# A change to a kernel

A Trainium2 kernel in Tile for eight cores. Each change is traced through the code before it is run; then its result is given, and at the end why.

## The reference

~~~python
import jax, jax.numpy as jnp
from jax import lax
import numpy as np
D_MODEL = 1024
BATCH = 1
SEQ = 1024
DEPTH = 1
GLA_HEADS = 4
GLA_V = D_MODEL // 2
GLA_DV = GLA_V // GLA_HEADS
GLA_DK = GLA_DV // 2
GLA_QK = GLA_HEADS * GLA_DK
GLA_GATE_RANK = 16
GLA_GATE_NORMALIZER = 16.0
HGRN_HEADS = 4
HGRN_V = D_MODEL - GLA_V
HGRN_DV = HGRN_V // HGRN_HEADS
HGRN_DK = 128
HGRN_K = HGRN_HEADS * HGRN_DK
MIX_WIDTH = GLA_V + HGRN_V
CHUNK = 64
D_FF = 4 * D_MODEL
N_MOD = 6
EPS = 1e-6
IN_SPLITS = (GLA_QK, GLA_QK, GLA_V, GLA_GATE_RANK, GLA_V,
             HGRN_K, HGRN_K, HGRN_V, HGRN_V)
IN_WIDTH = sum(IN_SPLITS)
IN_OFFSETS = [int(o) for o in np.cumsum(IN_SPLITS)[:-1]]
kernel_name = "hymba_style_gla_hgrn2_adaln_layer"
def rms_norm(x, gain=None):
    xf = x.astype(jnp.float32)
    y = xf * lax.rsqrt(jnp.mean(xf * xf, axis=-1, keepdims=True) + EPS)
    if gain is not None:
        y = y * gain.astype(jnp.float32)
    return y.astype(x.dtype)
def modulate(h, shift, scale):
    return h * (1.0 + scale[:, None, :]) + shift[:, None, :]
def split_heads(t, n_heads):
    b, s, w = t.shape
    return t.reshape(b, s, n_heads, w // n_heads).transpose(0, 2, 1, 3)
def merge_heads(t):
    b, h, s, d = t.shape
    return t.transpose(0, 2, 1, 3).reshape(b, s, h * d)
def chunk_gated_linear_attention(q, k, v, log_a, chunk):
    b, h, s, dk = q.shape
    dv = v.shape[-1]
    n = s // chunk
    q = q.reshape(b, h, n, chunk, dk)
    k = k.reshape(b, h, n, chunk, dk)
    v = v.reshape(b, h, n, chunk, dv)
    cum = jnp.cumsum(log_a.reshape(b, h, n, chunk, dk), axis=3)
    cum_mid = cum[:, :, :, chunk // 2 - 1:chunk // 2, :]
    cum_last = cum[:, :, :, chunk - 1:chunk, :]
    q_rel = q * jnp.exp(cum - cum_mid)
    k_rel = k * jnp.exp(cum_mid - cum)
    causal = jnp.tril(jnp.ones((chunk, chunk), dtype=bool))
    scores = jnp.where(causal, jnp.einsum('bhncd,bhnsd->bhncs', q_rel, k_rel), 0.0)
    o_intra = jnp.einsum('bhncs,bhnse->bhnce', scores, v)
    k_to_end = k * jnp.exp(cum_last - cum)
    chunk_update = jnp.einsum('bhncd,bhnce->bhnde', k_to_end, v)
    chunk_decay = jnp.exp(cum_last[:, :, :, 0, :])
    def step(state, inp):
        decay, update = inp
        return decay[..., None] * state + update, state
    state0 = jnp.zeros((b, h, dk, dv), dtype=q.dtype)
    _, states_prev = lax.scan(step, state0,
                              (jnp.moveaxis(chunk_decay, 2, 0), jnp.moveaxis(chunk_update, 2, 0)))
    states_prev = jnp.moveaxis(states_prev, 0, 2)
    o_inter = jnp.einsum('bhncd,bhnde->bhnce', q * jnp.exp(cum), states_prev)
    return (o_intra + o_inter).reshape(b, h, s, dv)
def hybrid_mixer(h, layer, w_in, gla_gate_w2, gla_gate_b2, gla_norm_g,
                 hgrn_lb_logits, hgrn_norm_g, w_out):
    f32 = jnp.float32
    proj = h @ w_in
    gq, gk, gv, g_lr, g_gate, hq, hf, hi, h_gate = jnp.split(proj, IN_OFFSETS, axis=-1)
    gate_logits = (g_lr @ gla_gate_w2 + gla_gate_b2).astype(f32)
    log_a_gla = jax.nn.log_sigmoid(gate_logits) / GLA_GATE_NORMALIZER
    o_gla = chunk_gated_linear_attention(
        split_heads(gq.astype(f32), GLA_HEADS) * (GLA_DK ** -0.5),
        split_heads(gk.astype(f32), GLA_HEADS),
        split_heads(gv.astype(f32), GLA_HEADS),
        split_heads(log_a_gla, GLA_HEADS), CHUNK)
    o_gla = merge_heads(rms_norm(o_gla, gla_norm_g)).astype(h.dtype) * jax.nn.silu(g_gate)
    lb = jnp.cumsum(jax.nn.softmax(hgrn_lb_logits.astype(f32), axis=0), axis=0)[layer]
    forget = lb + (1.0 - lb) * jax.nn.sigmoid(hf.astype(f32))
    o_hgrn = chunk_gated_linear_attention(
        split_heads(jax.nn.silu(hq.astype(f32)), HGRN_HEADS),
        split_heads(1.0 - forget, HGRN_HEADS),
        split_heads(hi.astype(f32), HGRN_HEADS),
        split_heads(jnp.log(forget), HGRN_HEADS), CHUNK)
    o_hgrn = merge_heads(rms_norm(o_hgrn, hgrn_norm_g)).astype(h.dtype) * jax.nn.silu(h_gate)
    return jnp.concatenate([o_gla, o_hgrn], axis=-1) @ w_out
def setup_float32(seed: int = 0) -> dict:
    key = jax.random.key(0)
    ks = jax.random.split(key, 14)
    nrm = jax.random.normal
    f32 = jnp.float32
    return {
        "x": nrm(ks[0], (BATCH, SEQ, D_MODEL), f32),
        "c": nrm(ks[1], (BATCH, D_MODEL), f32),
        "w_ada": nrm(ks[2], (DEPTH, D_MODEL, N_MOD * D_MODEL), f32) * (D_MODEL ** -0.5),
        "b_ada": nrm(ks[3], (DEPTH, N_MOD * D_MODEL), f32) * 0.02,
        "w_in": nrm(ks[4], (DEPTH, D_MODEL, IN_WIDTH), f32) * (D_MODEL ** -0.5),
        "gla_gate_w2": nrm(ks[5], (DEPTH, GLA_GATE_RANK, GLA_QK), f32) * (GLA_GATE_RANK ** -0.5),
        "gla_gate_b2": nrm(ks[6], (DEPTH, GLA_QK), f32) * 0.02,
        "gla_norm_g": 1.0 + 0.02 * nrm(ks[7], (DEPTH, GLA_DV), f32),
        "hgrn_lb_logits": nrm(ks[8], (DEPTH + 1, HGRN_K), f32) * 0.1,
        "hgrn_norm_g": 1.0 + 0.02 * nrm(ks[9], (DEPTH, HGRN_DV), f32),
        "w_out": nrm(ks[10], (DEPTH, MIX_WIDTH, D_MODEL), f32) * (MIX_WIDTH ** -0.5),
        "w_mlp1": nrm(ks[11], (DEPTH, D_MODEL, D_FF), f32) * (D_MODEL ** -0.5),
        "w_mlp2": nrm(ks[12], (DEPTH, D_FF, D_MODEL), f32) * (D_FF ** -0.5),
        "final_norm_g": 1.0 + 0.02 * nrm(ks[13], (D_MODEL,), f32),
    }
def reference_float32(x, c, w_ada, b_ada, w_in, gla_gate_w2, gla_gate_b2, gla_norm_g,
              hgrn_lb_logits, hgrn_norm_g, w_out, w_mlp1, w_mlp2, final_norm_g):
    cond = jax.nn.silu(c)
    for layer in range(DEPTH):
        mod = cond @ w_ada[layer] + b_ada[layer]
        shift1, scale1, gate1, shift2, scale2, gate2 = jnp.split(mod, N_MOD, axis=-1)
        h = modulate(rms_norm(x), shift1, scale1)
        y = hybrid_mixer(h, layer, w_in[layer], gla_gate_w2[layer], gla_gate_b2[layer],
                         gla_norm_g[layer], hgrn_lb_logits, hgrn_norm_g[layer], w_out[layer])
        x = x + gate1[:, None, :] * y
        h = modulate(rms_norm(x), shift2, scale2)
        y = jnp.square(jax.nn.relu(h @ w_mlp1[layer])) @ w_mlp2[layer]
        x = x + gate2[:, None, :] * y
    return rms_norm(x, final_norm_g)
_drawn_inputs = setup_float32
def setup_float32(seed=0):
    import zlib
    import numpy as np
    out = dict(_drawn_inputs(seed))
    spreads = {}
    factors = {'gla_gate_b2': 8.0,
     'gla_norm_g': 8.0,
     'hgrn_lb_logits': 8.0,
     'hgrn_norm_g': 8.0,
     'final_norm_g': 2.838}
    for name, (base, spread) in spreads.items():
        noise = np.random.default_rng([zlib.crc32(name.encode()), seed]).standard_normal(out[name].shape)
        drawn = base * np.exp(spread * noise) if base else spread * noise
        out[name] = __import__('jax').numpy.asarray(drawn.astype(out[name].dtype))
    for name, factor in factors.items():
        out[name] = (out[name] * factor).astype(out[name].dtype)
    return out
def setup_inputs():
    return {k: jnp.asarray(v).astype(jnp.bfloat16) for k, v in setup_float32(0).items()}
def reference(**inputs):
    out = reference_float32(**{k: v.astype(jnp.float32) for k, v in inputs.items()})
    return jax.tree.map(lambda v: v.astype(jnp.bfloat16), out)
~~~

## The kernel

This version passes the check below. Parts that the changes do not touch are left out, as marked.

~~~python
import ml_dtypes
import numpy as np
import concourse.bass as bass
import concourse.tile as tile
from concourse import mybir
from concourse.expressions import smax, smin
from concourse.libnrt import get_dma_mask_from_physical, logical_to_physical_core_id
from concourse.replica_groups import PhysicalAddress
from contextlib import ExitStack
F32 = mybir.dt.float32
BF16 = mybir.dt.bfloat16
ACT = mybir.ActivationFunctionType
ALU = mybir.AluOpType
AX = mybir.AxisListType
ENG = mybir.EngineType
ALL = ("core_a", "core_b", "hbm")
GROUPS = [list(range(8))]
EPS = 1e-6
def input_shard_spec():
    return {
        "c": (None, ALL),
        "w_ada": (None, ALL, None),
    }
def _core_table():
    tab = np.zeros((8, 128, 8), np.float32)
    for r in range(8):
        h = float(r >= 4)
        g = 1.0 - h
        tab[r, :, 0] = h
        tab[r, :, 1] = g
        tab[r, :, 3] = -h
        tab[r, :, 4] = np.log(1.0 if h else 0.25)
        tab[r, :, 6] = 1.0 if h else 1.0 / 16.0
        tab[r, :, 7] = -tab[r, :, 6]
    return tab
def kernel(tc, ins, outs):
# ... lines 37 to 44 left out
        mask_np[s, s % 64:] = 1.0
    cst_np = np.concatenate([np.eye(128, dtype=np.float32), mask_np], axis=1).astype(ml_dtypes.bfloat16)
    cst_d = nc.inline_tensor(cst_np, name="cst")
    pid = nc.partition_id(engines=[ENG.SP, ENG.Activation, ENG.Pool])
    mx = smax(pid - 4, 0)
    g = smin(smax(pid - 3, 0), 1)
    hd = pid - g * 4
    odd = pid % 2
    def at(v, hi):
        return nc.s_assert_within(v, 0, hi)
    with ExitStack() as st:
        per = st.enter_context(tc.tile_pool(name="per", bufs=1))
        psA = st.enter_context(tc.tile_pool(name="psA", bufs=1, space=bass.MemoryType.PSUM))
        early = per
        def bank(nm, tag, dt=F32):
            return psA.tile([128, 512 if dt == F32 else 1024], dt, name=nm, tag=tag)
        def ptile(sh, dt, nm, **kw):
            return per.tile(list(sh), dt, name=nm, **kw)
        mg0 = ptile([128, 8, 16], F32, "mg0")
        mg1 = ptile([128, 8, 32], F32, "mg1")
        mT = [ptile([128, 8, 64], BF16, f"mT{h}") for h in range(2)]
        h2x = [ptile([128, 2, 8, 64], BF16, f"h2x{h}") for h in range(2)]
        prx = [ptile([128, 8, 64], F32, f"prx{h}") for h in range(2)]
        xT = [[ptile([128, 8, 4, 64], BF16, f"xT{h}{b}") for b in range(2)] for h in range(2)]
        every = [ptile([128, 8, 512], BF16, f"every{h}") for h in range(2)]
        ones = ptile([128, 128], BF16, "ones")
        nc.vector.memset(ones[:], 1.0)
        nc.vector.memset(every[0][:], 0.0)
        nc.vector.memset(every[1][:, 0:2, :], 0.0)
        ms = ExitStack()
        ms.enter_context(tc.manual_schedule(engines={ENG.PE, ENG.Activation, ENG.DVE, ENG.SP, ENG.Pool}))
        tab = ptile([128, 8], F32, "tab")
        nc.gpsimd.dma_start(out=tab[:], in_=core_tab[bass.ds(pid, 1), :, :].rearrange("o p f -> (o p) f"))
        w2t = ptile([128, 128], BF16, "w2t")
        lrT = ptile([128, 8, 128], BF16, "lrT")
        b2t = ptile([1, 128], BF16, "b2t")
        nc.gpsimd.memset(w2t[:], 0.0)
        nc.gpsimd.memset(b2t[:], 0.0)
        nc.gpsimd.memset(lrT[:], 0.0)
        nc.gpsimd.dma_start(out=w2t[0:16, 0:64], in_=w2g[0, :, bass.ds(at(hd * 64, 192), 64)])
        nc.gpsimd.dma_start(out=b2t[:, 0:64], in_=b2g[:, bass.ds(at(hd * 64, 192), 64)])
        bada_t = ptile([48, 128], BF16, "bada_t")
        nc.gpsimd.dma_start(out=bada_t[:], in_=b_ada[0, :].rearrange("(j p) -> j p", p=128))
        cx = ExitStack()
        cc = cx.enter_context(tc.collective(
            replica_groups=GROUPS, shared_outs=[mg0[:], mg1[:], mT[0][:], mT[1][:], *(t[:] for p in xT for t in p),
                                               *(t[:, 1] for t in h2x), *(t[:] for t in prx), *(e[:] for e in every)], sems=14))
        big = []
        def after(i, j, why):
            tc.add_manual_dep(
                i.ins, j.ins.name,
                mybir.DependencyInfo(mybir.DependencyClass.Sync, mybir.DependencyReason.DATA), reason=why)
        def load(dst, src, depth=3):
            i = nc.sync.dma_start(out=dst, in_=src)
            big.append(i)
            if len(big) > depth:
                after(i, big[-1 - depth], "limit the loads in flight")
            return i
        def wcols(off, n):
            return w_in[0, :, bass.ds(at(off, 3600 - n), n)].rearrange("(k p) f -> p k f", p=128)
        xo = ptile([128, 1024], BF16, "xo")
        nc.sync.dma_start(out=xo[0:64, :], in_=x[0, bass.ds(at(pid * 64, 448), 64), :])
        nc.scalar.dma_start(out=xo[64:128, :], in_=x[0, bass.ds(at(pid * 64 + 512, 960), 64), :])
        c_t = ptile([128, 1], BF16, "c_t")
        nc.sync.dma_start(out=c_t[:], in_=c[0, :].rearrange("(p o) -> p o", o=1))
        wa0 = ptile([128, 2048], BF16, "wa0", tag="wa0")
        cst = ptile([128, 192], BF16, "cst")
        nc.sync.dma_start(out=cst[:], in_=cst_d[:, :])
        ident, mask = cst[:, 0:128], cst[:, 128:192]
        wlr = ptile([128, 8, 16], BF16, "wlr")
        nc.sync.dma_start(out=wlr[:], in_=w_in[0, :, 1024:1040].rearrange("(k p) f -> p k f", p=128))
        nc.sync.dma_start(out=wa0[:], in_=w_ada[0, :, 0:2048])
        wz = ptile([128, 8, 128], BF16, "wz")
        wq = ptile([128, 8, 128], BF16, "wq")
        wv = ptile([128, 8, 128], BF16, "wv")
        wg = ptile([128, 8, 128], BF16, "wg")
        nc.sync.dma_start(out=wz[:], in_=wcols(pid * 128 + 1552, 128))
        lbl = ptile([128, 2], BF16, "lbl")
        ng = ptile([128, 2], BF16, "ng")
        for i in range(2):
            nc.sync.dma_start(
                out=lbl[:, i:i + 1],
                in_=ins["hgrn_lb_logits"][i, bass.ds(at(hd * 128, 384), 128)].rearrange("(p o) -> p o", o=1))
        nc.sync.dma_start(out=ng[:, 0:1], in_=ins["gla_norm_g"][0, :].rearrange("(p o) -> p o", o=1))
        nc.sync.dma_start(out=ng[:, 1:2], in_=ins["hgrn_norm_g"][0, :].rearrange("(p o) -> p o", o=1))
        flagH, flagG = tab[:, 0:1], tab[:, 1:2]
        ones1 = ptile([1, 512], BF16, "ones1")
        nc.vector.memset(ones1[:], 1.0)
        epsc = ptile([128, 1], F32, "epsc")
        nc.vector.memset(epsc[:], EPS)
        scz = []
        for h in range(2):
# ... lines 137 to 146 left out
        nc.vector.tensor_tensor(xr[:], xs[:, 0:1], xs[:, 1:2], ALU.add)
        nc.scalar.activation(ct[:], c_t[:], ACT.Exp, scale=-1.0)
        nc.vector.tensor_scalar(ct[:], ct[:], 1.0, None, op0=ALU.add)
        nc.vector.reciprocal(ct[:], ct[:])
        cs = ptile([128, 1], BF16, "cs")
        nc.vector.tensor_tensor(cs[:], c_t[:], ct[:], ALU.mult)
        nc.scalar.activation(xr[:], xr[:], ACT.Ln, scale=1.0 / 1024, bias=epsc[:])
        nc.scalar.activation(xr[:], xr[:], ACT.Exp, scale=-0.5)
        xn = ptile([128, 1024], BF16, "xn")
        nc.vector.tensor_scalar(xn[:], xo[:], xr[:], None, op0=ALU.mult)
        def dummies(n):
            wm = bank(f"wm{len(warmed)}", "p2")
            warmed.append(n)
            for i in range(n):
                nc.tensor.matmul(wm[:, 0:128], ones[:], ones[:], start=True, stop=True)
        warmed = []
        dummies(40)
        pslr = bank("pslr", "p3", BF16)
        plv = pslr[:].rearrange("p (k c) -> p k c", k=8)
        for k in range(8):
            nc.tensor.transpose(plv[0:16, k, :], wlr[:, k, :], ident)
        nc.scalar.copy(lrT[0:16], plv[0:16])
        dummies(4)
        pst = bank("pst", "p0", BF16)
        ptv = pst[:].rearrange("p (k c) -> p k c", k=8)
        for k in range(8):
            nc.tensor.transpose(ptv[:, k, :], xn[:, k * 128:(k + 1) * 128], ident)
        xnT = [ptile([128, 8, 64], BF16, f"xnT{h}") for h in range(2)]
        nc.vector.tensor_copy(xnT[0][:], ptv[:, :, 0:64])
        psm = bank("psm", "p4")
        for j in range(16):
            nc.tensor.matmul(psm[:, j:j + 1], wa0[:, j * 128:(j + 1) * 128], cs[:], start=True, stop=True)
        mp0 = ptile([128, 16], F32, "mp0")
        mp_i = nc.vector.tensor_copy(mp0[:], psm[:, 0:16])
        nc.vector.tensor_scalar(w2t[:], w2t[:], flagG, None, op0=ALU.mult)
        inc = cc.remote_dma_broadcast_einops(mg0[:], mp0[:], remote_sem=cc.sems[0], repeat="R p f -> S p R f")
        cc.wait_inc(cc.sems[0], inc, acquire=[mg0[:]])
        def x_send(h):
            for b in range(2):
                inc = cc.remote_dma_broadcast_einops(
                    xT[h][b][:].rearrange("p r k c -> p r (k c)"), xnT[h][:, b * 4:b * 4 + 4, :].rearrange("p k c -> p (k c)"),
                    remote_sem=cc.sems[4 + 2 * h + b], repeat="R p f -> S p R f")
                cc.wait_inc(cc.sems[4 + 2 * h + b], inc, acquire=[xT[h][b][:]])
        x_send(0)
        psb = bank("psb", "p5", BF16)
        nc.tensor.transpose(psb[:, 0:48], bada_t[:], ident[0:48, 0:48])
        bad = ptile([128, 48], F32, "bad")
        nc.vector.tensor_copy(bad[:], psb[:, 0:48])
# ... lines 195 to 198 left out
        for hh in range(2):
            psz = bank(f"psz{hh}", f"p{6 + hh}")
            dummies(2 * hh)
            pzv = psz[:].rearrange("p (k c) -> p k c", k=4)
            for k in range(4):
                nc.tensor.matmul(pzv[:, k, :], lrT[:, hh * 4 + k, :], w2t[:], start=(k == 0), stop=False)
            nc.tensor.matmul(psz[:], identH[:], wz[:, hh * 4:hh * 4 + 4, :].rearrange("p k c -> p (k c)"), start=False, stop=True)
            nc.scalar.copy(wze[:, hh * 4:hh * 4 + 4, :], pzv)
# ... lines 207 to 217 left out
        def wqcols(off):
            return wcols(pid * 64 + mx * 64 + off, 64)
# ... lines 220 to 224 left out
        grow = ptile([128, 512], BF16, "grow")
# ... lines 226 to 238 left out
        def x_mod(h, b, on_pool=()):
            for i in range(4):
                k = b * 4 + i
                d = xm[h][b][:, i, :].rearrange("p (r c) -> p r c", r=8)
                if i == 3:
                    nc.scalar.activation(d, xT[h][b][:, :, i, :], ACT.Identity, scale=mod0[:, 8 + k:9 + k], bias=mod0[:, k:k + 1])
                else:
                    eng = nc.gpsimd if i in on_pool else nc.vector
                    eng.tensor_scalar(d, xT[h][b][:, :, i, :], mod0[:, 8 + k:9 + k], mod0[:, k:k + 1], op0=ALU.mult, op1=ALU.add)
        k4 = ptile([128, 8], F32, "k4")
        lb, ck, ab, nck, gain = (k4[:, i:i + 1] for i in range(5))
        def consts():
            lf32 = ptile([128, 2], F32, "lf32")
            nc.vector.tensor_copy(lf32[:], lbl[:])
            lm = ptile([128, 1], F32, "lm")
            nc.vector.tensor_tensor(lm[:], lf32[:, 0:1], lf32[:, 1:2], ALU.max)
            nc.vector.tensor_scalar(lf32[:], lf32[:], lm[:], None, op0=ALU.subtract)
            nc.scalar.activation(lf32[:], lf32[:], ACT.Exp)
            gf = ptile([128, 2], F32, "gf")
            nc.vector.tensor_copy(gf[:], ng[:])
            nc.vector.tensor_tensor(gf[:, 0:1], gf[:, 0:1], flagG, ALU.mult)
            nc.vector.scalar_tensor_tensor(gain, gf[:, 1:2], flagH, gf[:, 0:1], ALU.mult, ALU.add)
            ls = ptile([128, 1], F32, "ls")
            nc.vector.tensor_tensor(ls[:], lf32[:, 0:1], lf32[:, 1:2], ALU.add)
            nc.vector.reciprocal(ls[:], ls[:])
            nc.vector.scalar_tensor_tensor(lb, lf32[:, 0:1], ls[:], flagH, ALU.mult, ALU.mult)
            nc.vector.scalar_tensor_tensor(ck, lf32[:, 1:2], ls[:], flagH, ALU.mult, ALU.mult)
            nc.vector.tensor_tensor(ab, lb, flagG, ALU.add)
            nc.vector.tensor_scalar(nck, ck, -1.0, None, op0=ALU.mult)
        zp, qp, gp, vp = [None] * 2, [None] * 2, [None] * 2, [None] * 2
        def proj(w, h, nm, tag, bias=None, at=None):
            ps = bank(f"ps_{nm}{h}", tag)
            for k in range(8):
                nc.tensor.matmul(ps[:], w[:, k, :], xm[h][k // 4][:, k % 4, :], start=(k == 0), stop=(k == 7 and bias is None))
                if at is not None and k in at:
                    at[k]()
            if bias is not None:
                nc.tensor.matmul(ps[:], bias[:], ones1[:], start=False, stop=True)
            return ps
        def proj_v(h, rows, tag):
            if rows[0] == 0:
                vp[h] = bank(f"vp{h}", tag)
            for r in rows:
                for k in range(8):
                    nc.tensor.matmul(vp[h][:, r * 128:(r + 1) * 128], xm[h][k // 4][:, k % 4, r * 128:(r + 1) * 128], wv[:, k, :], start=(k == 0), stop=(k == 7))
        def sb(nm, h, dt=BF16, sh=(128, 512)):
            return ptile(sh, dt, f"{nm}{h}")
        SG, W, WG, LF, CUM, EP, EM, RHO, QR, KR, KT, V, U = ([None, None] for _ in range(13))
        mids = ptile([128, 17], F32, "mids")
        def z_a(h):
            SG[h] = sb("sg", h, F32)
            W[h] = sb("w", h, F32)
            nc.scalar.activation(SG[h][:], zp[h][:], ACT.Abs)
            nc.scalar.activation(SG[h][:], SG[h][:], ACT.Exp, scale=-1.0)
            nc.scalar.activation(SG[h][:], SG[h][:], ACT.Ln, bias=1.0)
        def z_w(h):
            nc.vector.scalar_tensor_tensor(W[h][:], zp[h][:], 0.0, SG[h][:], ALU.min, ALU.subtract)
        def z_b(h):
            LF[h] = sb("lf", h, F32)
            nc.scalar.activation(SG[h][:], W[h][:], ACT.Exp)
            nc.scalar.activation(LF[h][:], SG[h][:], ACT.Ln, scale=ck, bias=ab)
        def z_wg(h):
            WG[h] = sb("wgt", h, F32)
            nc.vector.tensor_scalar(WG[h][:], W[h][:], flagG, None, op0=ALU.mult)
        def z_scan(h):
            CUM[h] = sb("cum", h, F32)
            init = 0.0 if h == 0 else CUM[0][:, 511:512]
            nc.vector.tensor_tensor_scan(CUM[h][:], LF[h][:], WG[h][:], init, ALU.add, ALU.add)
            cv = CUM[h][:].rearrange("p (n c) -> p n c", c=64)
            mid = cv[:, :, 31:32]
            nc.vector.tensor_tensor(LF[h][:].rearrange("p (n c) -> p n c", c=64), cv, mid.to_broadcast([128, 8, 64]), ALU.subtract)
            nc.gpsimd.tensor_copy(mids[:, 1 + h * 8:9 + h * 8].unsqueeze(2), mid)
            RHO[h] = sb("rho", h, F32, (128, 8))
            lo = 1 - h
            nc.gpsimd.tensor_tensor(RHO[h][:, lo:8], mids[:, 1 + h * 8 + lo:9 + h * 8], mids[:, h * 8 + lo:8 + h * 8], ALU.subtract)
        def z_em(h):
            EM[h] = sb("em", h)
            nc.scalar.activation(EM[h][:], LF[h][:], ACT.Exp, scale=tab[:, 7:8])
            lo = 1 - h
            nc.scalar.activation(RHO[h][:, lo:8], RHO[h][:, lo:8], ACT.Exp, scale=tab[:, 6:7])
        def z_ep(h):
            EP[h] = sb("ep", h)
            nc.scalar.activation(EP[h][:], LF[h][:], ACT.Exp, scale=tab[:, 6:7], bias=tab[:, 4:5])
        def k_ts(h):
            KR[h] = sb("kr", h)
            nc.gpsimd.tensor_scalar(KR[h][:], SG[h][:], nck, ck, op0=ALU.mult, op1=ALU.add)
        def k_a(h):
            nc.vector.scalar_tensor_tensor(KR[h][0:64, :], qp[h][64:128, :], tab[0:64, 1:2], KR[h][0:64, :], ALU.mult, ALU.add)
        def sigm(dst, src, scale):
            t = ptile([128, 512], F32, f"sgm_{dst.tensor.name}", tag="sgm", bufs=2)
            nc.scalar.activation(t[:], src, ACT.Exp, scale=scale)
            def rest():
                nc.scalar.activation(t[:], t[:], ACT.Ln, bias=1.0)
                nc.scalar.activation(dst, t[:], ACT.Exp, scale=-1.0)
            return rest
        def q_act(h):
            QR[h] = sb("qr", h)
            return sigm(QR[h][:], qp[h][:], tab[:, 3:4])
        def q_pre(h):
            nc.vector.tensor_tensor(QR[h][:], QR[h][:], qp[h][:], ALU.mult)
        def k_fin(h):
            nc.vector.tensor_tensor(KR[h][:], KR[h][:], EM[h][:], ALU.mult)
        def q_fin(h):
            nc.vector.tensor_tensor(QR[h][:], QR[h][:], EP[h][:], ALU.mult)
        def v_evac(h, eng):
            V[h] = sb("v", h, BF16, (128, 4, 128))
            eng(V[h][:], vp[h][:].rearrange("p (r c) -> p r c", c=128))
        def g_act(h):
            U[h] = sb("u", h)
            sigm(U[h][:], gp[h][:], -1.0)()
        def g_mul(h):
            nc.vector.tensor_tensor(U[h][:], U[h][:], gp[h][:], ALU.mult)
        ktv = [None, None]
        def kt_pe(h):
            ktp = bank(f"ktp{h}", ("p2", "p6")[h], BF16)
            ktv[h] = ktp[:, 0:512].rearrange("p (r c) -> p r c", c=128)
            for r in range(4):
                nc.tensor.transpose(ktv[h][:, r, :], KR[h][:, r * 128:(r + 1) * 128], ident)
        def kt_ev(h, eng):
            KT[h] = sb("kt", h, BF16, (128, 4, 128))
            eng(KT[h][:], ktv[h])
        scv = [None, None]
        def sc_pe(h):
            scp = bank(f"scp{h}", f"p{6 + h}")
            scv[h] = scp[:, 0:256].rearrange("p (r c) -> p r c", c=64)
            for n in range(8):
                lo = (n % 2) * 64
                nc.tensor.matmul(scv[h][lo:lo + 64, n // 2, :], KR[h][:, n * 64:n * 64 + 64], QR[h][:, n * 64:n * 64 + 64], start=True, stop=True)
        def sc_ev(h):
            for lo in (0, 64):
                nc.vector.tensor_tensor(scz[h][lo:lo + 64, :, lo:lo + 64], scv[h][lo:lo + 64], mask[lo:lo + 64].unsqueeze(1).to_broadcast([64, 4, 64]), ALU.mult)
        up = [None, None]
        def u_pe(h):
            up[h] = []
            for par in range(2):
                lo = par * 64
                ub = bank(f"up{h}{par}", (("p4", "p0"), ("p5", "p0"))[h][par])
                uv = ub[:].rearrange("p (r c) -> p r c", c=128)
                for i in range(4):
                    nc.tensor.matmul(uv[:, i, :], KT[h][lo:lo + 64, i, :], V[h][lo:lo + 64, i, :], start=True, stop=True)
                up[h].append(uv)
        op = [None, None]
        Q = [None]
        TT = [[None] * 8, [None] * 8]
        def chain(h, fill):
            for n in range(8):
                u = up[h][n % 2][:, n // 2, :]
                Qn = ptile([128, 128], F32, f"Q{h}{n}", tag="Q", bufs=6)
                if h == 0 and n == 0:
                    nc.vector.tensor_copy(Qn[:], u)
                else:
                    T = ptile([128, 128], BF16, f"T{h}{n}", tag="T", bufs=8)
                    last = h == 1 and n == 7
                    if not last:
                        nc.vector.scalar_tensor_tensor(Qn[:], Q[0], RHO[h][:, n:n + 1], u, ALU.mult, ALU.add)
                    if n % 2 == 0 or n == 7:
                        nc.vector.tensor_scalar(T[:], Q[0], RHO[h][:, n:n + 1], None, op0=ALU.mult)
                    else:
                        nc.gpsimd.tensor_scalar(T[:], Q[0], RHO[h][:, n:n + 1], None, op0=ALU.mult)
                    TT[h][n] = T
                Q[0] = Qn[:]
                if n in fill:
                    fill[n]()
        def intra(h):
            op[h] = bank(f"op{h}", ("p2", "p4")[h])
            for i in range(4):
                nc.tensor.matmul(op[h][:, i * 128:i * 128 + 128], V[h][:, i, :], scz[h][:, i, :], start=(i == 0), stop=False)
        def inter(h):
            for n in range(8):
                if TT[h][n] is not None:
                    nc.tensor.matmul(op[h][:, n * 64:n * 64 + 64], TT[h][n][:], QR[h][:, n * 64:n * 64 + 64], start=False, stop=(n == 7))
        SQ = [None, None]
        def norm_a(h):
            SQ[h] = sb("sq", h)
            nc.scalar.activation(SQ[h][:], op[h][:], ACT.Square)
        def norm_u(h):
            nc.vector.scalar_tensor_tensor(U[h][:], op[h][:], gain, U[h][:], ALU.mult, ALU.mult)
        ssp = [None, None]
        mix = [None, None]
        def norm_pe(h):
            ssp[h] = bank(f"ssp{h}", "p0")
            nc.tensor.matmul(ssp[h][:], ones[:], SQ[h][:], start=True, stop=True)
        def norm_ln(h):
            nc.scalar.activation(W[h][:], ssp[h][:], ACT.Ln, scale=1.0 / 128, bias=epsc[:])
            nc.scalar.activation(SQ[h][:], W[h][:], ACT.Exp, scale=-0.5)
        def norm_b(h):
            mix[h] = nc.vector.tensor_tensor(U[h][:], U[h][:], SQ[h][:], ALU.mult)
            inc = cc.remote_dma_broadcast_einops(
                mT[h][:], U[h][:].rearrange("p (s f) -> p s f", s=8), remote_sem=cc.sems[2 + h], rearrange="R p S f -> S p R f")
            cc.wait_inc(cc.sems[2 + h], inc, acquire=[mT[h][:]])
        mod1 = ptile([128, 32], F32, "mod1")
        def mod_part():
            psm1 = bank("psm1", "p1")
            for j in range(32):
                nc.tensor.matmul(psm1[:, j:j + 1], wa1[j // 16][:, (j % 16) * 128:(j % 16 + 1) * 128], cs[:], start=True, stop=True)
            return psm1
        def mod_send(psm1):
            mp1 = ptile([128, 32], F32, "mp1")
            nc.scalar.copy(mp1[:], psm1[:, 0:32])
            inc = cc.remote_dma_broadcast_einops(mg1[:], mp1[:], remote_sem=cc.sems[1], repeat="R p f -> S p R f")
            cc.wait_inc(cc.sems[1], inc, acquire=[mg1[:]])
        def mod_a():
            nc.vector.tensor_reduce(mod1[:], mg1[:].rearrange("p r j -> p j r"), axis=AX.X, op=ALU.add)
        def mod_b():
            nc.vector.tensor_tensor(mod1[:], mod1[:], bad[:, 16:48], ALU.add)
            nc.vector.tensor_scalar(mod1[:, 16:24], mod1[:, 16:24], 1.0, None, op0=ALU.add)
        x1T = ptile([128, 8, 128], F32, "x1T")
        s2, ssq, ypv = [None, None], [None, None], [[None, None], [None, None]]
        def out_pe(h, b):
            yp = bank(f"yp{h}{b}", (("p2", "p0"), ("p3", "p4"))[h][b])
            yv = yp[:, 0:256].rearrange("p (m c) -> p m c", m=4)
            for m in range(4):
                for k in range(8):
                    lo = (b * 4 + m) * 128
                    nc.tensor.matmul(yv[:, m, :], wo[k // 4][:, k % 4, lo:lo + 128], mT[h][:, k, :], start=(k == 0), stop=(k == 7))
            ypv[h][b] = yv
        def out_x(h, b):
            rs = slice(h * 64, h * 64 + 64)
            if b == 0:
                s2[h] = ptile([128, 8, 64], BF16, f"s2{h}")
            for i in range(4):
                m = b * 4 + i
                nc.vector.scalar_tensor_tensor(x1T[:, m, rs], ypv[h][b][:, i, :], mod1[:, m:m + 1], xoT[:, m, rs], ALU.mult, ALU.add)
            nc.scalar.activation(s2[h][:, b * 4:b * 4 + 4, :], x1T[:, b * 4:b * 4 + 4, rs], ACT.Square)
        def out_ss(h):
            ssq[h] = bank(f"ssq{h}", ("p6", "p0")[h])
            for m in range(8):
                nc.tensor.matmul(ssq[h][:, 0:64], ones[:], s2[h][:, m, :], start=(m == 0), stop=(m == 7))
        r2 = [None, None]
        def out_ln(h):
            r2[h] = ptile([128, 64], F32, f"r2{h}")
            nc.scalar.activation(r2[h][:], ssq[h][:, 0:64], ACT.Ln, scale=1.0 / 1024, bias=epsc[:])
            nc.scalar.activation(r2[h][:], r2[h][:], ACT.Exp, scale=-0.5)
        def out_norm(h):
            rs = slice(h * 64, h * 64 + 64)
            hn = ptile([128, 8, 64], F32, f"hn{h}", tag=("wv", "wg")[h])
            nc.vector.tensor_tensor(hn[:], x1T[:, :, rs], r2[h][:].unsqueeze(1).to_broadcast([128, 8, 64]), ALU.mult)
            for m in range(8):
                d, sc, sh = h2x[h][:, 0, m, :], mod1[:, 16 + m:17 + m], mod1[:, 8 + m:9 + m]
                if m % 3 == 1:
                    nc.scalar.activation(d, hn[:, m, :], ACT.Identity, scale=sc, bias=sh)
                else:
                    (nc.gpsimd if m % 3 == 2 else nc.vector).tensor_scalar(d, hn[:, m, :], sc, sh, op0=ALU.mult, op1=ALU.add)
        def pair_send(dst, src, sem):
            for arm in tc.SwitchCoreId([ENG.Pool]):
                peer = logical_to_physical_core_id(arm.logical ^ 1, arm.node_id_4)
                m = get_dma_mask_from_physical(arm.pa.phys, peer)
                assert m == 0xFFFF
                pa = PhysicalAddress.from_phys(peer, node_id=arm.node_id_4)
                cc.remote_dma(dst, src, remote_sem=cc.sems[sem], pid=pa.pnc, routing_id=pa.rid, dma_engine_mask=m)
        def pair_wait(dst, sem):
            cc.wait_inc(cc.sems[sem], 16, acquire=[dst])
        uh = []
        nb = [0]
        def mlp1(h, js, sides, mid=None, sq=True):
            pu = bank(f"pu{nb[0]}", ("p2", "p1", "p6", "p2", "p2", "p1", "p6", "p3")[nb[0]])
            n = 64 * len(sides)
            pv = pu[:].rearrange("p (j c) -> p j c", c=n)
            lo = sides[0] * 64
            for jj, j in enumerate(js):
                for k in range(8):
                    nc.tensor.matmul(pv[:, jj, :], w1[j // 2][:, k, (j % 2) * 128:(j % 2 + 1) * 128],
                                     h2x[h][:, sides[0]:sides[-1] + 1, k, :], start=(k == 0), stop=(k == 7))
                if mid is not None and jj == 3:
                    mid()
            ur = ptile([128, 512], BF16, f"ur{nb[0]}", tag=f"kt{nb[0] % 2}")
            nb[0] += 1
            uv = ur[:].rearrange("p (j c) -> p j c", c=n)
            def square():
                nc.scalar.activation(ur[:], pu[:], ACT.Relu)
                nc.vector.tensor_tensor(uh[h][:, js[0]:js[-1] + 1, lo:lo + n], uv, uv, ALU.mult)
            if sq:
                square()
            return square
        def mlp2(dst, h, j, m, lo, n, start, stop):
            nc.tensor.matmul(dst, w2[m // 4 * 4 + j // 4][:, j % 4, (m % 4) * 128:(m % 4 + 1) * 128], uh[h][:, j, lo:lo + n], start=start, stop=stop)
        pw = []
        xp = []
        def gated(h, b, src, eng):
            for i in range(4):
                m = b * 4 + i
                if eng is nc.scalar:
                    nc.scalar.activation(pw[h][:, m, :], src[:, i, :], ACT.Copy, scale=mod1[:, 24 + m:25 + m])
                else:
                    nc.vector.tensor_scalar(pw[h][:, m, :], src[:, i, :], mod1[:, 24 + m:25 + m], None, op0=ALU.mult)
        x2T = []
        sq2 = []
        ssf = []
        pf = []
        def fin_x(h):
            nc.vector.tensor_tensor(xp[h][:], x1T[:, :, h * 64:h * 64 + 64], prx[h][:], ALU.add)
        def fin_ev(h, m, src):
            nc.vector.scalar_tensor_tensor(x2T[h][:, m, :], src, mod1[:, 24 + m:25 + m], xp[h][:, m, :], ALU.mult, ALU.add)
        def fin_sq(h, lo, n):
            nc.scalar.activation(sq2[h][:, lo:lo + n, :], x2T[h][:, lo:lo + n, :], ACT.Square)
        def fin_pe(h, m):
            for o in (0, 64):
                nc.tensor.matmul(ssf[h][o:o + 64, 0:1], sq2[h][:, m, :], ones[:, 0:1], start=(m == 0), stop=(m == 7))
            o = (m // 4) * 64
            nc.tensor.transpose(pf[h][o:o + 64, (m % 4) * 128:(m % 4 + 1) * 128], x2T[h][:, m, :], ident)
        fin = [None, None]
        def fin_out(h):
            rf = ptile([128, 1], F32, f"rf{h}")
            nc.scalar.activation(rf[:], ssf[h][:, 0:1], ACT.Ln, scale=1.0 / 1024, bias=epsc[:])
            nc.scalar.activation(rf[:], rf[:], ACT.Exp, scale=-0.5)
            fin[h] = ptile([128, 512], BF16, f"fin{h}", tag=f"kr{h}")
            nc.vector.scalar_tensor_tensor(fin[h][:], pf[h][:, 0:512], rf[:], grow[:], ALU.mult, ALU.mult)
        def gather(h):
            for arm in tc.SwitchCoreId([ENG.Pool]):
                rank = arm.logical % 8
                node = arm.node_id_4
                base = arm.logical - rank
                root = logical_to_physical_core_id(base, node)
                if rank == 0:
                    nc.gpsimd.tensor_copy(every[h][:, 0, :], fin[h][:])
                    inbound = 0
                    for src in range(1, 8):
                        m = get_dma_mask_from_physical(logical_to_physical_core_id(base + src, node), root)
                        inbound += bin(m).count("1")
                    cc.wait_inc(cc.sems[12 + h], inbound, acquire=[every[h][:]])
                else:
                    pa = PhysicalAddress.from_phys(root, node_id=node)
                    cc.remote_dma(
                        every[h][:, rank, :], fin[h][:], remote_sem=cc.sems[12 + h], pid=pa.pnc, routing_id=pa.rid,
                        dma_engine_mask=get_dma_mask_from_physical(arm.pa.phys, root))
            for b in range(2):
                nc.sync.dma_start(
                    out=out[0, h * 512:(h + 1) * 512, b * 512:(b + 1) * 512].rearrange("(r j) f -> j r f", j=64),
                    in_=every[h][b * 64:(b + 1) * 64, :, :])
        dve, act = nc.vector.tensor_copy, nc.scalar.copy
        x_mod(0, 0)
        x_mod(0, 1)
        ev_i = nc.scalar.copy(xnT[1][:], ptv[:, :, 64:128])
        after(i_wg, ev_i, "behind the gather")
        x_send(1)
        nc.gpsimd.memset(every[1][:, 2:5, :], 0.0)
        zp[0] = proj(wze, 0, "z", "p4", b2t)
        qp[0] = proj(wq, 0, "q", "p6")
        consts()
        z_a(0)
        z_w(0)
        z_wg(0)
        z_b(0)
        x_mod(1, 0)
        k_ts(0)
        x_mod(1, 1, on_pool=(0, 1))
        proj_v(0, (0, 1, 2, 3), "p0")
        nc.scalar.copy(xoT[:], pov)
        z_scan(0)
        v_evac(0, act)
        q_rest = q_act(0)
        z_em(0)
        k_a(0)
        k_fin(0)
        q_rest()
        z_ep(0)
        def g0_kt():
            gp[0] = proj(wg, 0, "g", "p3")
            kt_pe(0)
            kt_ev(0, dve)
        zp[1] = proj(wze, 1, "z", "p5", b2t, at={3: g0_kt, 5: lambda: u_pe(0)})
        q_pre(0)
        g_act(0)
        z_a(1)
        def qs():
            q_fin(0)
            sc_pe(0)
        psm1 = mod_part()
        def sm():
            sc_ev(0)
            mod_send(psm1)
        chain(0, {1: qs, 4: sm})
        nc.gpsimd.memset(every[1][:, 5:8, :], 0.0)
        qp[1] = proj(wq, 1, "q", "p7")
        intra(0)
        inter(0)
        norm_a(0)
        g_mul(0)
        norm_u(0)
        norm_pe(0)
        norm_ln(0)
        z_w(1)
        mod_a()
        norm_b(0)
        z_wg(1)
        mod_b()
        w1 = []
        for i in range(8):
            t = ptile([128, 8, 256], BF16, f"w1_{i}")
            i_ld = load(t[:], w_m1[0, :, bass.ds(at(odd * 2048 + i * 256, 3840), 256)].rearrange("(k p) f -> p k f", p=128))
            if i == 3:
                after(i_ld, mix[0], "let the exchange pass")
            w1.append(t)
        w2 = []
        for i in range(8):
            t = ptile([128, 4, 512], BF16, f"w2_{i}", tag=("xT00", "xT01", "xT10", "xT11", "wa1_0", "wa1_1", "xm10", "xm11")[i])
            load(t[:], w_m2[0, bass.ds(at(odd * 2048 + (i % 4) * 512, 3584), 512), (i // 4) * 512:(i // 4 + 1) * 512].rearrange(
# ... lines 636 to 638 left out
        k_ts(1)
        proj_v(1, (0, 1, 2, 3), "p1")
        z_scan(1)
        q_act(1)()
        def out0():
            out_pe(0, 0)
            out_pe(0, 1)
        v_evac(1, act)
        z_em(1)
        gp[1] = proj(wg, 1, "g", "p3", at={3: out0})
        out_x(0, 0)
        out_x(0, 1)
# ... lines 651 to 661 left out
        def us1():
            u_pe(1)
            sc_pe(1)
        uh[:] = [ptile([128, 16, 128], BF16, f"uh{h}", tag=f"xm0{h}") for h in range(2)]
        square = mlp1(0, range(0, 8), (0,), sq=False, mid=us1)
        g_act(1)
        chain(1, {1: lambda: sc_ev(1)})
        square()
        pair_wait(h2x[0][:, 1], 8)
        intra(1)
        def inter1():
            inter(1)
            norm_a(1)
            g_mul(1)
            norm_u(1)
        def ss1():
            norm_pe(1)
            norm_ln(1)
            norm_b(1)
        mlp1(0, range(8, 16), (0,), mid=inter1)
        ss1()
        mlp1(0, range(0, 8), (1,))
        mlp1(0, range(8, 16), (1,))
        def ya_pe(b, mid=None):
            y = bank(f"ya{b}", ("p5", "p7")[b])
            yv = y[:].rearrange("p (m c) -> p m c", c=128)
            for i0 in (0, 2):
                for j0 in (0, 8):
                    for i in (i0, i0 + 1):
                        for j in range(j0, j0 + 8):
                            mlp2(yv[:, i, :], 0, j, b * 4 + i, 0, 128, i == 0 and j == 0, i == 3 and j == 15)
                if i0 == 0 and mid is not None:
                    mid()
            gated(0, b, yv[:, :, 64:128], nc.scalar)
            ya.append(yv)
# ... lines 697 to 699 left out
        def out1():
            for b in range(2):
                out_pe(1, b)
                out_x(1, b)
        def ss2():
            out_ss(1)
            out_ln(1)
            out_norm(1)
            pair_send(h2x[1][:, 1], h2x[1][:, 0], 9)
        ya_pe(0, mid=out1)
        ss2()
        ya_pe(1)
        pair_send(prx[0][:], pw[0][:], 10)
        pair_wait(h2x[1][:, 1], 9)
        mlp1(1, range(0, 8), (0,))
        mlp1(1, range(0, 8), (1,))
        pair_wait(prx[0][:], 10)
        x2T[:] = [ptile([128, 8, 64], BF16, f"x2T{h}", tag=("wa0", "wz")[h]) for h in range(2)]
        sq2[:] = [ptile([128, 8, 64], BF16, f"sq2{h}", tag=f"s2{h}") for h in range(2)]
        fin_x(0)
        mlp1(1, range(8, 16), (1,))
        for m in range(8):
            fin_ev(0, m, ya[m // 4][:, m % 4, 0:64])
        for q in range(2):
            fin_sq(0, q * 4, 4)
        mlp1(1, range(8, 16), (0,))
        for b in range(2):
            y = bank(f"yc{b}", ("p4", "p0")[b])
            yv = y[:, 0:256].rearrange("p (m c) -> p m c", c=64)
            for i in range(4):
                for j in range(16):
                    mlp2(yv[:, i, :], 1, j, b * 4 + i, 64, 64, j == 0, j == 15)
            if b == 0:
                ssf[:] = [bank(f"ssf{h}", "p6") for h in range(2)]
                pf[:] = [bank(f"pf{h}", "p3", BF16) for h in range(2)]
                for m in range(8):
                    fin_pe(0, m)
                fin_out(0)
            gated(1, b, yv, (nc.scalar, nc.vector)[b])
        pair_send(prx[1][:], pw[1][:], 11)
        pair_wait(prx[1][:], 11)
        gather(0)
        for b in range(4):
            yb = bank(f"yb{b}", ("p2", "p1", "p5", "p7")[b])
            for i in range(2):
                for j in range(16):
                    mlp2(yb[:, i * 64:(i + 1) * 64], 1, j, 2 * b + i, 0, 64, j == 0, j == 15)
            if b == 0:
                fin_x(1)
            for i in range(2):
                fin_ev(1, 2 * b + i, yb[:, i * 64:(i + 1) * 64])
            fin_sq(1, 2 * b, 2)
        for m in range(8):
            fin_pe(1, m)
        fin_out(1)
        gather(1)
        cx.close()
        ms.close()
~~~

## The check

Each version is built for the chip and then run in the instruction-level simulator with its race detector on. The run must end, and the outputs must be finite and agree with the reference within bounds. A version can fail by a data race, a semaphore race, a deadlock, NaN or inf, wrong values, a read of memory that it has not written, or a refusal by the build. The simulator fills memory that was never written with NaN and refuses most reads of bytes that still belong to an earlier tile. Tile gives a tile its slot at its first write; tiles of one tag take their slots in the order in which the code first writes them, while other ready work may be reordered; a deadlock over slots is found when the kernel is built.

## Change 1, to the kernel above

~~~diff
--- before.py
+++ after.py
@@ -9,6 +9,7 @@
 from contextlib import ExitStack
 F32 = mybir.dt.float32
 BF16 = mybir.dt.bfloat16
+U16 = mybir.dt.uint16
 ACT = mybir.ActivationFunctionType
 ALU = mybir.AluOpType
 AX = mybir.AxisListType
@@ -66,11 +67,11 @@
         h2x = [ptile([128, 2, 8, 64], BF16, f"h2x{h}") for h in range(2)]
         prx = [ptile([128, 8, 64], F32, f"prx{h}") for h in range(2)]
         xT = [[ptile([128, 8, 4, 64], BF16, f"xT{h}{b}") for b in range(2)] for h in range(2)]
-        every = [ptile([128, 8, 512], BF16, f"every{h}") for h in range(2)]
+        every = [ptile([128, 8, 512 + 2 * h], (BF16, U16)[h], f"every{h}") for h in range(2)]
         ones = ptile([128, 128], BF16, "ones")
         nc.vector.memset(ones[:], 1.0)
         nc.vector.memset(every[0][:], 0.0)
-        nc.vector.memset(every[1][:, 0:2, :], 0.0)
+        nc.vector.memset(every[1][:, 0:2, :], 0)
         ms = ExitStack()
         ms.enter_context(tc.manual_schedule(engines={ENG.PE, ENG.Activation, ENG.DVE, ENG.SP, ENG.Pool}))
         tab = ptile([128, 8], F32, "tab")
@@ -491,7 +492,7 @@
         uh = []
         nb = [0]
         def mlp1(h, js, sides, mid=None, sq=True):
-            pu = bank(f"pu{nb[0]}", ("p2", "p1", "p6", "p2", "p2", "p1", "p6", "p3")[nb[0]])
+            pu = bank(f"pu{nb[0]}", ("p2", "p1", "p6", "p2", "p2", "p1", "p6", "p2")[nb[0]])
             n = 64 * len(sides)
             pv = pu[:].rearrange("p (j c) -> p j c", c=n)
             lo = sides[0] * 64
@@ -531,47 +532,49 @@
             nc.vector.scalar_tensor_tensor(x2T[h][:, m, :], src, mod1[:, 24 + m:25 + m], xp[h][:, m, :], ALU.mult, ALU.add)
         def fin_sq(h, lo, n):
             nc.scalar.activation(sq2[h][:, lo:lo + n, :], x2T[h][:, lo:lo + n, :], ACT.Square)
-        def fin_pe(h, m):
+        def fin_pe(h, m, first, last):
             for o in (0, 64):
-                nc.tensor.matmul(ssf[h][o:o + 64, 0:1], sq2[h][:, m, :], ones[:, 0:1], start=(m == 0), stop=(m == 7))
+                nc.tensor.matmul(ssf[h][o:o + 64, 0:1], sq2[h][:, m, :], ones[:, 0:1], start=first, stop=last)
             o = (m // 4) * 64
             nc.tensor.transpose(pf[h][o:o + 64, (m % 4) * 128:(m % 4 + 1) * 128], x2T[h][:, m, :], ident)
-        fin = [None, None]
-        def fin_out(h):
-            rf = ptile([128, 1], F32, f"rf{h}")
-            nc.scalar.activation(rf[:], ssf[h][:, 0:1], ACT.Ln, scale=1.0 / 1024, bias=epsc[:])
-            nc.scalar.activation(rf[:], rf[:], ACT.Exp, scale=-0.5)
-            fin[h] = ptile([128, 512], BF16, f"fin{h}", tag=f"kr{h}")
-            nc.vector.scalar_tensor_tensor(fin[h][:], pf[h][:, 0:512], rf[:], grow[:], ALU.mult, ALU.mult)
-        def gather(h):
+        fin = [ptile([128, 512 + 2 * h], (BF16, U16)[h], f"fin{h}") for h in range(2)]
+        rf = [ptile([128, 1], F32, "rf0")[:], fin[1][:, 512:514].bitcast(F32)]
+        def fin_r(h):
+            rl = ptile([128, 1], F32, f"rl{h}")
+            nc.scalar.activation(rl[:], ssf[h][:, 0:1], ACT.Ln, scale=1.0 / 1024, bias=epsc[:])
+            nc.scalar.activation(rf[h], rl[:], ACT.Exp, scale=-0.5)
+        def gather(moves, sem, last=1):
             for arm in tc.SwitchCoreId([ENG.Pool]):
                 rank = arm.logical % 8
                 node = arm.node_id_4
                 base = arm.logical - rank
                 root = logical_to_physical_core_id(base, node)
                 if rank == 0:
-                    nc.gpsimd.tensor_copy(every[h][:, 0, :], fin[h][:])
+                    for dst, src in moves:
+                        nc.gpsimd.tensor_copy(dst(0), src)
                     inbound = 0
                     for src in range(1, 8):
                         m = get_dma_mask_from_physical(logical_to_physical_core_id(base + src, node), root)
                         inbound += bin(m).count("1")
-                    cc.wait_inc(cc.sems[12 + h], inbound, acquire=[every[h][:]])
+                    if last:
+                        cc.wait_inc(cc.sems[12 + sem], inbound * last, acquire=[every[sem][:]])
                 else:
                     pa = PhysicalAddress.from_phys(root, node_id=node)
-                    cc.remote_dma(
-                        every[h][:, rank, :], fin[h][:], remote_sem=cc.sems[12 + h], pid=pa.pnc, routing_id=pa.rid,
-                        dma_engine_mask=get_dma_mask_from_physical(arm.pa.phys, root))
-            for b in range(2):
-                nc.sync.dma_start(
-                    out=out[0, h * 512:(h + 1) * 512, b * 512:(b + 1) * 512].rearrange("(r j) f -> j r f", j=64),
-                    in_=every[h][b * 64:(b + 1) * 64, :, :])
+                    for dst, src in moves:
+                        cc.remote_dma(
+                            dst(rank), src, remote_sem=cc.sems[12 + sem], pid=pa.pnc, routing_id=pa.rid,
+                            dma_engine_mask=get_dma_mask_from_physical(arm.pa.phys, root))
+        def fin_cols(c0, w):
+            nc.vector.tensor_tensor(fin[1][:, c0:c0 + w].bitcast(BF16), pf[1][:, c0:c0 + w], grow[:, c0:c0 + w], ALU.mult)
+        def fin_send(c0, w, last):
+            gather([(lambda r: every[1][:, r, c0:c0 + w], fin[1][:, c0:c0 + w])], 1, last)
         dve, act = nc.vector.tensor_copy, nc.scalar.copy
         x_mod(0, 0)
         x_mod(0, 1)
         ev_i = nc.scalar.copy(xnT[1][:], ptv[:, :, 64:128])
         after(i_wg, ev_i, "behind the gather")
         x_send(1)
-        nc.gpsimd.memset(every[1][:, 2:5, :], 0.0)
+        nc.gpsimd.memset(every[1][:, 2:5, :], 0)
         zp[0] = proj(wze, 0, "z", "p4", b2t)
         qp[0] = proj(wq, 0, "q", "p6")
         consts()
@@ -608,7 +611,7 @@
             sc_ev(0)
             mod_send(psm1)
         chain(0, {1: qs, 4: sm})
-        nc.gpsimd.memset(every[1][:, 5:8, :], 0.0)
+        nc.gpsimd.memset(every[1][:, 5:8, :], 0)
         qp[1] = proj(wq, 1, "q", "p7")
         intra(0)
         inter(0)
@@ -722,7 +725,8 @@
             fin_ev(0, m, ya[m // 4][:, m % 4, 0:64])
         for q in range(2):
             fin_sq(0, q * 4, 4)
-        mlp1(1, range(8, 16), (0,))
+        ssf[:] = [bank(f"ssf{h}", "p6") for h in range(2)]
+        pf[:] = [bank(f"pf{h}", "p3", BF16) for h in range(2)]
         for b in range(2):
             y = bank(f"yc{b}", ("p4", "p0")[b])
             yv = y[:, 0:256].rearrange("p (m c) -> p m c", c=64)
@@ -730,28 +734,52 @@
                 for j in range(16):
                     mlp2(yv[:, i, :], 1, j, b * 4 + i, 64, 64, j == 0, j == 15)
             if b == 0:
-                ssf[:] = [bank(f"ssf{h}", "p6") for h in range(2)]
-                pf[:] = [bank(f"pf{h}", "p3", BF16) for h in range(2)]
                 for m in range(8):
-                    fin_pe(0, m)
-                fin_out(0)
+                    fin_pe(0, m, m == 0, m == 7)
+                fin_r(0)
+                nc.vector.scalar_tensor_tensor(fin[0][:], pf[0][:, 0:512], rf[0], grow[:], ALU.mult, ALU.mult)
+                gather([(lambda r: every[0][:, r, :], fin[0][:])], 0)
+                for q in range(2):
+                    nc.sync.dma_start(
+                        out=out[0, 0:512, q * 512:(q + 1) * 512].rearrange("(r j) f -> j r f", j=64),
+                        in_=every[0][q * 64:(q + 1) * 64, :, :])
             gated(1, b, yv, (nc.scalar, nc.vector)[b])
         pair_send(prx[1][:], pw[1][:], 11)
         pair_wait(prx[1][:], 11)
-        gather(0)
+        mlp1(1, range(8, 16), (0,))
         for b in range(4):
-            yb = bank(f"yb{b}", ("p2", "p1", "p5", "p7")[b])
-            for i in range(2):
+            yb = bank(f"yb{b}", ("p5", "p7", "p1", "p4")[b])
+            ms2 = (b, b + 4)
+            for i, m in enumerate(ms2):
                 for j in range(16):
-                    mlp2(yb[:, i * 64:(i + 1) * 64], 1, j, 2 * b + i, 0, 64, j == 0, j == 15)
+                    mlp2(yb[:, i * 64:(i + 1) * 64], 1, j, m, 0, 64, j == 0, j == 15)
             if b == 0:
                 fin_x(1)
-            for i in range(2):
-                fin_ev(1, 2 * b + i, yb[:, i * 64:(i + 1) * 64])
-            fin_sq(1, 2 * b, 2)
-        for m in range(8):
-            fin_pe(1, m)
-        fin_out(1)
-        gather(1)
+            if b == 2:
+                for m in (0, 4, 1, 5):
+                    fin_pe(1, m, m == 0, False)
+                fin_cols(0, 256)
+                fin_send(0, 256, 0)
+            if b == 3:
+                for m in (2, 6):
+                    fin_pe(1, m, False, False)
+                fin_cols(256, 128)
+                fin_send(256, 128, 0)
+            for i, m in enumerate(ms2):
+                fin_ev(1, m, yb[:, i * 64:(i + 1) * 64])
+                fin_sq(1, m, 1)
+        for m in (3, 7):
+            fin_pe(1, m, False, m == 7)
+        fin_r(1)
+        fin_cols(384, 128)
+        fin_send(384, 130, 3)
+        for q in range(4):
+            for p in (2 * q, 2 * q + 1):
+                rows, rms = every[1][:, p, 0:512].bitcast(BF16), every[1][:, p, 512:514].bitcast(F32)
+                nc.vector.tensor_scalar(rows, rows, rms, None, op0=ALU.mult)
+            for b, eng in ((0, nc.sync), (1, nc.scalar)):
+                eng.dma_start(
+                    out=out[0, 512 + q * 128:640 + q * 128, b * 512:(b + 1) * 512].rearrange("(r j) f -> j r f", j=64),
+                    in_=every[1][b * 64:(b + 1) * 64, 2 * q:2 * q + 2, 0:512].bitcast(BF16))
         cx.close()
         ms.close()
~~~

### Trace

1. The hunks in order.
   - `U16` is added.
   - `every[1]` becomes U16 `[128, 8, 514]`, and its memsets take integer 0.
   - `pu7` moves from bank tag p3 to p2.
   - `fin_pe` takes explicit `first`/`last`.
   - `fin` gets its own tiles instead of tags kr0/kr1, and `fin[1]` is U16 `[128, 514]`.
   - `rf[1]` is columns 512:514 of `fin[1]` seen as F32.
   - `gather` takes a list of moves, a semaphore index and a multiplier `last`.
   - `fin_cols` and `fin_send` are new.
   - Gather 0 moves into the `yc` loop.
   - `mlp1(1, range(8, 16), (0,))` moves behind `pair_wait(prx[1][:], 11)`.
   - The `yb` banks become p5, p7, p1, p4, with the m pair (b, b+4).
   - Half 1 is sent in three pieces. The rms multiply happens after arrival, and the output goes out in eight DMAs on SP and ACT.

2. Layout and alignment. A row of `every[1]` is 514·2 = 1028 bytes. The rms of row p starts at 1028p + 1024, a multiple of 4 for p = 0, 3 and 7. In `fin[1]` it starts at byte 1024. The Trainium skill's SBUF page asks for a start at a multiple of the element size, and both F32 views meet it. `[128, 2]` U16 becomes `[128, 1]` F32, which is the shape of a pointer scalar. The BF16 views keep the element size.

3. Is every byte of `every[1]` written before it is read? The memsets cover rows 0:2, 2:5 and 5:8 with `:` in the last dimension, so columns 512:514 are included. On ranks 1 to 7 the closing `tensor_scalar` reads 0 and multiplies by an F32 0, which is finite. On rank 0 the pieces are 0:256, 256:384 and 384:514. They add up to 514, with no gap or overlap.

4. Does the root's local copy damage the F32 bits? `nc.gpsimd.tensor_copy(dst(0), src)` is U16 to U16. Values up to 65535 are exact even through fp32, and no half of a float is read as a BF16 NaN. The bits survive.

5. Order of `uh[1]`. The `yc` products read `uh[1][:, j, 64:128]` for j = 0..15. Those columns come from pu5 (j 0:8) and pu6 (j 8:16), both with side 1 and both issued earlier. The `yb` products read columns 0:64, from pu4 and from the moved pu7. pu7 stands before the `yb` loop. Nothing reads a column early.

6. Banks by tag, in order of first write.
   - p2: pu4, pu7.
   - p3: yp10 (read by `out_x`), pf0, pf1.
   - p6: pu6 (read by its Relu), ssf0, ssf1.
   - p4: yp11, yc0 (read by `gated(1, 0)`), yb3.
   - p0: ssq1, yc1.
   - p5: ya0, yb0. p7: ya1, yb1. p1: pu5, yb2.

   The last readers of ya0 and ya1 are `fin_ev(0, ...)` and `gated(0, ...)`, both before `yb`. pf1 first writes after the multiply that reads pf0. No tile waits for a reader issued behind it on the same queue. With pu7 left on p3 the order would also have been pf0, pu7, pf1, so the move to p2 only relieves pressure.

7. Accumulation in `ssf[1]`. The order of m is 0, 4, 1, 5, then 2, 6, then 3, 7. `first` is true only for m = 0 and `last` only for m = 7. The halves at partitions 0 and 64 lie in different quadrants, so by the PSUM page one start does not clear the other half's bits. The interleaved `yb` groups and transposes use other banks. The sum holds all eight terms.

8. Does a piece leave before its columns are complete? The transpose for m lands at rows (m // 4)·64, columns (m % 4)·128. After 0, 4, 1, 5 columns 0:256 are full on all 128 rows, and `fin_cols(0, 256)` reads exactly those. After 2 and 6, columns 256:384 are full; after 3 and 7, columns 384:512. Each x2T slice exists: `fin_ev` for b = 0 and 1 precedes the b == 2 block, b = 2 precedes the b == 3 block, and b = 3 precedes the tail.

9. PE writes bank p3 again while DVE reads it in `fin_cols`. These are one tile and one bank, and Tile orders a same-bank pair of two engines within a tensor. Cycle check: the m = 2 transpose waits for `fin_cols(0, 256)` and for `fin_ev(1, 2)`. DVE runs them in that order, and they need only yb2 and earlier transposes. PE issued those earlier, so no cycle forms.

10. Semaphore 13. Each sender issues three remote DMAs, each adding the popcount of its mask. The root waits once, in the last call, for `inbound * last` = 3 × the sum over seven senders. Calls with `last=0` place no wait. Could other increments satisfy it early? Only those 21 transfers carry `cc.sems[13]`, and the wait needs all of them. Semaphore 12 keeps one transfer per sender and multiplier 1. No partial count is used.

11. Root's Pool in gather 0 now blocks before `pair_send(prx[1][:], pw[1][:], 11)`. Do peers need that send to deliver `fin[0]`? `fin[0]` depends on prx[0] (semaphore 10), and every core sent that earlier. The send on 11 feeds only half 1. The root's partner is merely delayed, and no cycle follows.

12. Early remote writes against the root's memsets. A peer's first piece derives from its x2T[1], hence from mT[1], which needs the root's own broadcast in `norm_b(1)`. That broadcast is traced after the last memset of `every[1]`. FIFO on Pool alone does not synchronise Q7 cores, by the GPSIMD page. The printed dependency through mT[1] and later exchanges is the same one that the old `gather(1)` rested on, and the new first piece also lies behind the prx[1] exchange. How the collective orders earlier writes to a shared out is not printed, but the new sends cross no point that removes that chain.

13. Source lifetime. While columns 0:256 of `fin[1]` are read by a DMA, DVE writes 256:384 and ACT writes 512:514. The bytes are disjoint. `fin_r(1)` writes the rms before `fin_send(384, 130, 3)`.

14. After the wait, `acquire=[every[1][:]]` covers the whole tile, so the DVE multiplies come behind it. The multiply is exactly in place and has equal input and output patterns, so a two-port mode does not shift data. Output q takes rows 2q and 2q+1, with both multiplies traced before it. `out[0, 512+q*128:...]` as `j r f` is `[64, 2, 512]`, matching the source. q = 0 starts at token 512; q = 3 ends at 1024.

15. Values: `pf*grow` rounded to BF16, then times rms and rounded again. That is one more rounding than before, still relative to each element.

16. Operands: `fin_cols` has one PSUM input and one SBUF input, both starting at partition 0, and an SBUF output. No Pool instruction touches PSUM.

17. Space: `fin` leaves the kr tags and `every[1]` gains 32 bytes, about 2.2 KiB in all. Tiles in left-out lines prevent a total, so some doubt remains.

18. Weighing: no fault was found. The riskiest new access is the F32 scalar carried in columns 512:514. It is closed by `fin_send(384, 130, 3)` together with the single wait on `inbound * last`. The residual risks are SBUF space and the builder's treatment of several sends under one semaphore. The forecast is a pass.

Verdict before the run: it passes the check (chance of passing: 80 in 100).

### Result

The version passed the check.

## Why change 1 passed

A near version produced NaN or inf:

~~~text
concourse.bass_interp.WorkerFailure: Worker process crashed during simulation: 6 (exit code 1), 7 (exit code 1)
Worker 6 raised bass_rust.NonfiniteError: fin1_478 has 2 nan elements, 0.01201923076923077%
(The other workers' errors are in this exception's `raised`, and on stderr.)
~~~

From that version to this one (the hunks that bear on the fault; 2 others are left out):

~~~diff
--- before.py
+++ after.py
@@ -10,4 +10,5 @@
 F32 = mybir.dt.float32
 BF16 = mybir.dt.bfloat16
+U16 = mybir.dt.uint16
 ACT = mybir.ActivationFunctionType
 ALU = mybir.AluOpType
@@ -67,9 +68,9 @@
         prx = [ptile([128, 8, 64], F32, f"prx{h}") for h in range(2)]
         xT = [[ptile([128, 8, 4, 64], BF16, f"xT{h}{b}") for b in range(2)] for h in range(2)]
-        every = [ptile([128, 8, 512 + 2 * h], BF16, f"every{h}") for h in range(2)]
+        every = [ptile([128, 8, 512 + 2 * h], (BF16, U16)[h], f"every{h}") for h in range(2)]
         ones = ptile([128, 128], BF16, "ones")
         nc.vector.memset(ones[:], 1.0)
         nc.vector.memset(every[0][:], 0.0)
-        nc.vector.memset(every[1][:, 0:2, :], 0.0)
+        nc.vector.memset(every[1][:, 0:2, :], 0)
         ms = ExitStack()
         ms.enter_context(tc.manual_schedule(engines={ENG.PE, ENG.Activation, ENG.DVE, ENG.SP, ENG.Pool}))
@@ -537,5 +538,5 @@
             o = (m // 4) * 64
             nc.tensor.transpose(pf[h][o:o + 64, (m % 4) * 128:(m % 4 + 1) * 128], x2T[h][:, m, :], ident)
-        fin = [ptile([128, 512 + 2 * h], BF16, f"fin{h}") for h in range(2)]
+        fin = [ptile([128, 512 + 2 * h], (BF16, U16)[h], f"fin{h}") for h in range(2)]
         rf = [ptile([128, 1], F32, "rf0")[:], fin[1][:, 512:514].bitcast(F32)]
         def fin_r(h):
@@ -565,5 +566,5 @@
                             dma_engine_mask=get_dma_mask_from_physical(arm.pa.phys, root))
         def fin_cols(c0, w):
-            nc.vector.tensor_tensor(fin[1][:, c0:c0 + w], pf[1][:, c0:c0 + w], grow[:, c0:c0 + w], ALU.mult)
+            nc.vector.tensor_tensor(fin[1][:, c0:c0 + w].bitcast(BF16), pf[1][:, c0:c0 + w], grow[:, c0:c0 + w], ALU.mult)
         def fin_send(c0, w, last):
             gather([(lambda r: every[1][:, r, c0:c0 + w], fin[1][:, c0:c0 + w])], 1, last)
@@ -775,10 +776,10 @@
         for q in range(4):
             for p in (2 * q, 2 * q + 1):
-                rows, rms = every[1][:, p, 0:512], every[1][:, p, 512:514].bitcast(F32)
+                rows, rms = every[1][:, p, 0:512].bitcast(BF16), every[1][:, p, 512:514].bitcast(F32)
                 nc.vector.tensor_scalar(rows, rows, rms, None, op0=ALU.mult)
             for b, eng in ((0, nc.sync), (1, nc.scalar)):
                 eng.dma_start(
                     out=out[0, 512 + q * 128:640 + q * 128, b * 512:(b + 1) * 512].rearrange("(r j) f -> j r f", j=64),
-                    in_=every[1][b * 64:(b + 1) * 64, 2 * q:2 * q + 2, 0:512])
+                    in_=every[1][b * 64:(b + 1) * 64, 2 * q:2 * q + 2, 0:512].bitcast(BF16))
         cx.close()
         ms.close()
~~~

The riskiest place is the F32 rms carried in the last two 16-bit columns: `rf = [ptile([128, 1], F32, "rf0")[:], fin[1][:, 512:514].bitcast(F32)]`. The piece `fin_send(384, 130, 3)` moves those columns in the tile's own dtype.

In the near version that dtype was BF16. The low half of an F32 is arbitrary bits, and some patterns are BF16 NaN. The message fits: 2 elements at 0.01201923076923077% means 16640 elements, which is 128 × 130, exactly the last piece of `fin1`. The reading access is likely the `cc.remote_dma` of that piece, since the message names only the tensor.

Here `(BF16, U16)[h]` makes `fin[1]` and `every[1]` integer, so the move and the root's `nc.gpsimd.tensor_copy(dst(0), src)` see no float. U16 values are below 2^24 and therefore exact even through fp32. BF16 returns only on real values: `fin[1][:, c0:c0 + w].bitcast(BF16)`, `every[1][:, p, 0:512].bitcast(BF16)` and, in the output DMAs, `every[1][b * 64:(b + 1) * 64, 2 * q:2 * q + 2, 0:512].bitcast(BF16)`. That the simulator rejects NaN patterns comes from the message; the layout comes from the code.

Delivery is covered by one declared count, `inbound * last`, for three pieces per sender, with `acquire=[every[sem][:]]` holding the later multiplies.

On a chip. No chip run of this version is shown, and a pass in the simulator leaves that open.

The trace in hindsight. Step 4 decided it: U16 keeps half of a float from being read as a BF16 NaN, which is what the near run shows.

Step 11 is false: "Root's Pool in gather 0 now blocks". `cc.wait_inc` by default executes nothing and holds no engine; later accesses to `every[0]` wait, and the send on 11 is none of them, so the partner is not delayed by it.

Step 10's "The root waits once" is false likewise: the count is declared, and this core's later accesses to `every[1]` wait. Its 21 transfers recount correctly as 7 × 3.

Step 17's "about 2.2 KiB" is false: 1024 + 1028 + 32 + 4 = 2088 bytes, 2.04 KiB before padding.

The pass settles space, and several sends on one semaphore, for the build and simulator only. Steps 12 and 17 leaned on unprinted matter.

To carry over. When F32 bits ride in spare columns of a 16-bit tile, check the dtype under which every copy and DMA moves them: an integer dtype serves for the carrier, as here, with float views only where the bytes really are that float.
